# A change to a kernel

A Trainium2 kernel in raw Bass. Each change is traced through the code before it is run; then its result is given, and at the end why.

## The inputs

From the reference program:

~~~python
D_MODEL = 1024
BATCH = 1
SEQ = 256
DEPTH = 2
CHUNK = 64
Q_BLOCK = 128
D_FF = 2816
C_CONV = 512
CONV_WIDTH = 31
N_HEADS = 8
NOPE_DIM = 64
ROPE_DIM = 32
QK_DIM = NOPE_DIM + ROPE_DIM
V_DIM = 64
Q_LORA = 256
KV_LORA = 256
ROPE_THETA = 10000.0
EPS = 1e-6
D_IN = 2 * C_CONV + Q_LORA + KV_LORA + ROPE_DIM + 2 * D_MODEL
kernel_name = 'hybrid_conformer_mla_gated'
_drawn_inputs = setup_inputs
def setup_inputs(seed: int = 0) -> dict:
    key = jax.random.key(seed)
    ks = jax.random.split(key, 32)
    def nrm(k, shape, fan_in):
        return jax.random.normal(k, shape, jnp.float32) * fan_in ** -0.5
    def gain(k, shape):
        return 1.0 + 0.05 * jax.random.normal(k, shape, jnp.float32)
    def small(k, shape, s):
        return s * jax.random.normal(k, shape, jnp.float32)
    x = jax.random.normal(ks[0], (BATCH, SEQ, D_MODEL), jnp.float32)
    offset = jax.random.randint(ks[1], (BATCH, 1), 0, 1024, dtype=jnp.int32)
    positions = offset + jnp.arange(SEQ, dtype=jnp.int32)[None, :]
    return {
        'x': x,
        'positions': positions,
        'ffn1_norm': gain(ks[2], (DEPTH, D_MODEL)),
        'ffn1_w_gate': nrm(ks[3], (DEPTH, D_MODEL, D_FF), D_MODEL),
        'ffn1_w_up': nrm(ks[4], (DEPTH, D_MODEL, D_FF), D_MODEL),
        'ffn1_w_down': nrm(ks[5], (DEPTH, D_FF, D_MODEL), D_FF),
        'mix_norm': gain(ks[6], (DEPTH, D_MODEL)),
        'w_in': nrm(ks[7], (DEPTH, D_MODEL, D_IN), D_MODEL),
        'gate_bias': small(ks[8], (DEPTH, 2, D_MODEL), 0.1),
        'conv_w': nrm(ks[9], (DEPTH, CONV_WIDTH, C_CONV), CONV_WIDTH),
        'conv_b': small(ks[10], (DEPTH, C_CONV), 0.02),
        'conv_ln_g': gain(ks[11], (DEPTH, C_CONV)),
        'conv_ln_b': small(ks[12], (DEPTH, C_CONV), 0.02),
        'w_conv_out': nrm(ks[13], (DEPTH, C_CONV, D_MODEL), C_CONV),
        'cq_norm': gain(ks[14], (DEPTH, Q_LORA)),
        'ckv_norm': gain(ks[15], (DEPTH, KV_LORA)),
        'w_uq': nrm(ks[16], (DEPTH, Q_LORA, N_HEADS * QK_DIM), Q_LORA),
        'w_ukv': nrm(ks[17], (DEPTH, KV_LORA, N_HEADS * (NOPE_DIM + V_DIM)), KV_LORA),
        'q_norm': gain(ks[18], (DEPTH, QK_DIM)),
        'k_norm': gain(ks[19], (DEPTH, QK_DIM)),
        'w_mla_out': nrm(ks[20], (DEPTH, N_HEADS * V_DIM, D_MODEL), N_HEADS * V_DIM),
        'w_out': nrm(ks[21], (DEPTH, D_MODEL, D_MODEL), D_MODEL),
        'ffn2_norm': gain(ks[22], (DEPTH, D_MODEL)),
        'ffn2_w_gate': nrm(ks[23], (DEPTH, D_MODEL, D_FF), D_MODEL),
        'ffn2_w_up': nrm(ks[24], (DEPTH, D_MODEL, D_FF), D_MODEL),
        'ffn2_w_down': nrm(ks[25], (DEPTH, D_FF, D_MODEL), D_FF),
    }
def setup_inputs(seed=0):
    import zlib
    import numpy as np
    out = dict(_drawn_inputs(seed))
    spreads = {}
    factors = {'gate_bias': 3.198,
     'conv_b': 2.993,
     'conv_ln_b': 6.404,
     'cq_norm': 8.0,
     'ckv_norm': 7.192,
     'q_norm': 8.0,
     'k_norm': 8.0}
    for name, (base, spread) in spreads.items():
        noise = np.random.default_rng([zlib.crc32(name.encode()), seed]).standard_normal(out[name].shape)
        drawn = base * np.exp(spread * noise) if base else spread * noise
        out[name] = __import__('jax').numpy.asarray(drawn.astype(out[name].dtype))
    for name, factor in factors.items():
        out[name] = (out[name] * factor).astype(out[name].dtype)
    return out
~~~

## The kernel

This version passes the check below. Parts that the changes do not touch are left out, as marked.

~~~python
from contextlib import ExitStack
import numpy as np
import concourse.bass as bass
from concourse import mybir
ALU = mybir.AluOpType
ACT = mybir.ActivationFunctionType
AX = mybir.AxisListType
F32 = mybir.dt.float32
F32R = mybir.dt.float32r
BF16 = mybir.dt.bfloat16
I32 = mybir.dt.int32
U16 = mybir.dt.uint16
P = 128
DEPTH = 2
D = 1024
SEQ = 256
TT = SEQ // P
# ... lines 18 to 22 left out
CT = C // P
W = 31
H = 8
NOPE, ROPE, VD = 64, 32, 64
# ... lines 27 to 40 left out
U_FFN = 3 * NCH
# ... lines 42 to 44 left out
UM = U_FFN
assert U_LAYER % RING == 0 and U_LAYER % RAW == 0
M_PR, M_C01, M_UQ, M_UKV, M_C23, M_G, M_MLA, M_CO, M_WO = 0, 2, 4, 5, 6, 8, 16, 18, 20
# ... lines 48 to 78 left out
def trunk(nc, a):
    with ExitStack() as ctx:
        def sb(name, shape, dt=F32):
# ... lines 82 to 90 left out
        gThi = sb("gThi", [P, 4, SEQ], F32R)
        gTlo = sb("gTlo", [P, 4, SEQ], F32R)
# ... lines 93 to 96 left out
        vtok = sb("vtok", [P, TT, H, VD])
# ... lines 98 to 100 left out
        pT = sb("pT", [P, 2, 3 * P])
        bias = sb("bias", [P, C])
        mask = sb("mask", [P, SEQ])
        ident = sb("ident", [P, P])
        stats = sb("stats", [P, TT, 6])
# ... lines 106 to 138 left out
        prob = tail.rearrange("p (t k) -> p t k", t=TT)
        ctok = cu[:, :, W - 1:W - 1 + SEQ].rearrange("p (t a) n -> p t a n", t=TT)
        gain_rows = [cacc[0:DEPTH * KD, f, 0:P] for f in range(2)]
        bank = ctx.enter_context(nc.psum_tensor("bank", [P, 8, 512], F32))
# ... lines 143 to 183 left out
        acc_done = sem("acc_done")
# ... lines 185 to 211 left out
        qkt_ready = sem("qkt_ready")
        s_done = sem("s_done")
        max_ready = sem("max_ready")
# ... lines 215 to 217 left out
        pt_done = sem("pt_done")
        pt_ready = sem("pt_ready")
        pv_done = sem("pv_done")
        ot_hi = sem("ot_hi")
        ot_lo = sem("ot_lo")
        tap = sem("tap")
        conv_turned = sem("conv_turned")
        ln_stats = sem("ln_stats")
# ... lines 226 to 235 left out
        co_done = sem("co_done")
# ... lines 237 to 274 left out
        def _(sp):
# ... lines 276 to 279 left out
            def gate_up(l, f, c, c0, h):
                u0 = unit_gu(f, c0, h)
                dst = raw[:, slot(u0, RAW), 0:2048].rearrange("p (k g n) -> p k g n", k=4, g=2)
                rows = slice(4 * h * P, 4 * (h + 1) * P)
# ... lines 284 to 302 left out
            def first_quarter(u, q, landed):
                c, h = u // 2, u % 2
                dst = raw[:, slot(u, RAW), 0:2048].rearrange("p (k g n) -> p k g n", k=4, g=2)
                rows = slice((4 * h + 2 * q) * P, (4 * h + 2 * q + 2) * P)
                sp.wait_ge(wlo_ready, u + 1)
                for g, w in enumerate((wg[0], wu[0])):
                    sp.dma_start(dst[:, 2 * q:2 * q + 2, g, :],
                                 w[0, rows, c * FC:(c + 1) * FC].rearrange("(k p) n -> p k n", p=P)).then_inc(landed, 16)
# ... lines 311 to 377 left out
            for h in range(2):
                sp.wait_ge(last_new, h + 1)
                sp.dma_start(a["out"][0, P:SEQ, h * 512:(h + 1) * 512], x[:, 1, h * 512:(h + 1) * 512]).then_inc(stored, 16)
# ... lines 381 to 383 left out
        def _(pool):
            nc.gpsimd.memset(ident[:, :], 0.0).then_inc(const_ready, 1)
# ... lines 386 to 392 left out
            def norm(l, n):
                for t in range(TT):
                    pool.wait_ge(ms_ready, per_norm(l, n, t))
                    root(rs[:, t:t + 1], ms[:, t:t + 1]).then_inc(rs_ready, 1)
# ... lines 397 to 495 left out
        def _(pe):
# ... lines 497 to 504 left out
            def turn_factors(f):
                n = DEPTH * KD
                pe.wait_ge(fgain_landed[f], 16)
                nc.tensor.transpose(bank[:, f, 0:n], gain_rows[f], ident[0:n, 0:n]).then_inc(fgain_turned, 1)
            def hT(k, t=None):
# ... lines 510 to 515 left out
            def norm(l, n, t):
                if n == 1:
                    pe.wait_ge(h_ready, l * TT + t + 1)
                else:
                    pe.wait_ge(x_new, l * 6 + (n * TT + t + 1))
                for h in range(2):
                    if t:
                        pe.wait_ge(nlo, per_norm_half(l, n, 0, h))
                    for k in range(4):
                        o = (4 * h + k) * P
                        rows = htok[:, t * D + o:t * D + o + P] if n == 1 else x[:, t, o:o + P]
                        ins = nc.tensor.transpose(bank[:, 6 + h, k * P:(k + 1) * P], rows, ident[:, :])
                    ins.then_inc(ntr, 1)
            def ffn(l, f):
# ... lines 530 to 583 left out
                def first_gate_up():
                    for h in range(2):
                        for q in range(2):
# ... lines 587 to 590 left out
                            elif (h, q) == (0, 1):
                                first_turn(1, 1)
                                turn_factors(1)
                            elif (h, q) == (1, 1):
# ... lines 595 to 597 left out
                def second_gate_up(t):
                    for h in range(2):
                        for k in range(4):
                            if t == 0 and k == 0:
                                pe.wait_ge(first_lo, 3 + h)
                            elif t == 0 and k == 2:
                                unit_waits(pe, 0, 2 + h)
                            ins = products(gu_bank(1, t), hT(4 * h + k, t), wt(2 + h, 2048, 4, k, slice(0, 2 * FC)),
# ... lines 606 to 608 left out
                        elif h == 1:
                            ins.then_inc(gu_done, 1)
                def turn(c, t):
                    pe.wait_ge(gu_ready, per_ffn(l, f, c, t))
                    for k in range(2):
                        ins = nc.tensor.transpose(bank[:, 6 + t, k * P:(k + 1) * P], gu[:, t, k * P:(k + 1) * P],
                                                  ident[:, :])
                    ins.then_inc(gtr, 1)
                def down(c, c0, t, last=False, between=None):
# ... lines 618 to 623 left out
                    for k, m in order:
                        if between and (k, m) == (1, 0):
                            between()
# ... lines 627 to 634 left out
                    elif last:
                        ins.then_inc(acc_done, 1)
                def first():
# ... lines 638 to 644 left out
                    else:
                        gate_up(0, 0, 0, between=lambda: norm(l, n, 1))
# ... lines 647 to 654 left out
                def last():
                    c = NCH - 1
                    for t in range(TT):
# ... lines 658 to 661 left out
                        if t == 1 and (l, f) != (DEPTH - 1, 1):
                            pe.wait_ge(glo, per_ffn(l, f, c, 1))
                            norm(l + f, 1 - f, 0)
# ... lines 665 to 672 left out
            def latents_turn(l):
                for j in range(2):
                    pe.wait_ge(pr_norm, l + 1)
                    for k in range(2):
                        for t in range(TT):
                            o = (k * TT + t) * P
                            ins = nc.tensor.transpose(bank[:, 6 + j, o:o + P],
                                                      pr[:, t, (2 * j + k) * P:(2 * j + k + 1) * P], ident[:, :])
                    ins.then_inc(lat_tr, 1)
            def conv_in(l, j, base, b0, between=None):
                for g in range(2):
                    u = UM + base + g
                    unit_waits(pe, l, u)
                    for ct in range(2):
                        if between and (g, ct) == (1, 0):
                            between(l)
                        for k in range(KD):
                            ins = products(bank[:, b0 + g, ct * SEQ:(ct + 1) * SEQ],
                                           wt(u, 2048, KD, k, slice(ct * P, (ct + 1) * P)), hT(k),
                                           start=(k == 0), stop=(k == KD - 1))
                    ins.then_inc(unit_free, 1)
            def head_turn(l, h):
                if h == 0:
                    pe.wait_ge(pool_step, (l + 1) * N_ROT)
                    pe.wait_ge(qk_norm, l + 1)
                else:
                    pe.wait_ge(qkt_ready, l * (2 * H) + 2 * h)
                for j, tok in enumerate((qtok, ktok)):
                    for t in range(TT):
                        o = j * SEQ + t * P
                        ins = nc.tensor.transpose(bank[0:QK, 4, o:o + P], tok[:, t, h, :], ident[:, :])
                ins.then_inc(qkt_done, 1)
            def head_scores(l, h):
                pe.wait_ge(qkt_ready, l * (2 * H) + 2 * h + 2)
                if h:
                    pe.wait_ge(max_ready, l * (2 * H) + 2 * h)
                q = qkT[0:QK, h % 2, :]
                nc.tensor.matmul(bank[:, 5, 0:P], q[:, 0:P], q[:, SEQ:SEQ + P], start=True, stop=True)
                nc.tensor.matmul(bank[:, 5, P:3 * P], q[:, P:2 * P], q[:, SEQ:2 * SEQ], start=True,
# ... lines 712 to 741 stand in the diff
                                           start=(i == 0 and k == 0), stop=(i == units - 1 and k == 1))
                    if t == 1:
                        ins.then_inc(unit_free, 1)
                    elif i == units - 1:
                        ins.then_inc(done, 1)
            def conv_turn(l, t):
# ... lines 748 to 754 stand in the diff
                pe.wait_ge(ln_ready, (l + 1) * TT)
                for ct in range(CT):
                    for t in range(TT):
                        o = (ct % 2) * SEQ + t * P
                        ins = nc.tensor.transpose(bank[:, 6 + ct // 2, o:o + P],
                                                  ctok[:, t, ct // 2, (ct % 2) * P:(ct % 2 + 1) * P], ident[:, :])
                ins.then_inc(ln_turned, 1)
            def mixer(l):
                for t in range(TT):
                    for h in range(2):
                        u = UM + M_PR + h
# ... lines 766 to 768 left out
                        for k in range(4):
                            if (t, h, k) == (0, 1, 2):
                                norm(l, 1, 1)
                            for m in range(2):
                                ins = products(bank[:, 2 * t + m, 0:PR // 2], hT(4 * h + k, t),
# ... lines 774 to 777 left out
                        elif h == 1:
                            ins.then_inc(pr_done, 1)
                conv_in(l, 0, M_C01, 4, between=latents_turn)
                for t in range(TT):
                    if t == 0:
                        unit_waits(pe, l, UM + M_UQ)
                        pe.wait_ge(lat_lo, l * 4 + 2)
                        pe.wait_ge(pr_ready, (l + 1) * 2)
                    for k in range(2):
                        for b, c0, c1 in q_pieces(t):
                            ins = products(b, gT(k, t), wt(UM + M_UQ, 2 * H * QK, 2, k, slice(c0, c1)),
                                           start=(k == 0), stop=(k == 1))
                    ins.then_inc(unit_free if t else q_done, 1)
                for t in range(TT):
                    if t == 0:
                        unit_waits(pe, l, UM + M_UKV)
                        pe.wait_ge(lat_lo, l * 4 + 4)
                        pe.wait_ge(cu_ready, l * 2 + 1)
                    for k in range(2):
                        for m in range(2):
                            ins = products(bank[:, 3 + 2 * t + m, :], gT(2 + k, t),
                                           wt(UM + M_UKV, 2048, 2, k, slice(m * 512, (m + 1) * 512)),
# ... lines 800 to 803 left out
                for u8 in range(8):
                    g, kh = u8 // 2, u8 % 2
                    b0 = 2 if g % 2 == 0 else 0
# ... lines 807 to 817 stand in the diff
                            if g == 1:
                                pe.wait_ge(cu_ready, l * 2 + 2)
                            elif g > 1:
# ... lines 821 to 851 stand in the diff
                def y_turn(t):
                    for h in range(2):
                        pe.wait_ge(y_ready, l * 4 + t * 2 + h + 1)
                        for k in range(4):
                            o = (4 * h + k) * P
                            ins = nc.tensor.transpose(bank[:, 2 * t + h, k * P:(k + 1) * P], gates[:, t, o:o + P],
# ... lines 858 to 869 stand in the diff
            pe.wait_ge(const_ready, 4)
            turn_factors(0)
            keep_busy(1)
# ... lines 873 to 877 left out
        def _(act):
            def split(l, u0, turns=0):
# ... lines 880 to 882 left out
                nc.scalar.activation(whi[:, slot(u0, RING), 0:USED[u0]], raw[:, slot(u0, RAW), 0:USED[u0]],
                                     ACT.Copy).then_inc(whi_ready, 1)
# ... lines 885 to 891 left out
            def first_split(u, q):
# ... lines 893 to 898 left out
                nc.scalar.activation(whi[:, slot(u, RING), cols], raw[:, slot(u, RAW), cols],
                                     ACT.Copy).then_inc(whi_ready if q else first_hi, 1)
            def gained_round(l, n, t, h):
                act.wait_ge(ntr, per_norm_half(l, n, t, h))
                act.wait_ge(fgain_ready, n // 2 + 1)
                for k in range(4 * h, 4 * h + 4):
                    ins = nc.scalar.activation(hThi[:, k, t * P:(t + 1) * P],
                                               bank[:, norm_bank(l, n, t, h), (k - 4 * h) * P:(k - 4 * h + 1) * P],
                                               ACT.Copy,
# ... lines 908 to 911 left out
            def factors(f):
                act.wait_ge(fgain_turned, f + 1)
                nc.scalar.activation(fgain[:, f, :, :].rearrange("p l k -> p (l k)"), bank[:, f, 0:DEPTH * KD],
                                     ACT.Copy).then_inc(fgain_ready, 1)
# ... lines 916 to 921 left out
            def norm_round(l, n, t):
                for h in range(2):
                    act.wait_ge(ntr, per_norm_half(l, n, t, h))
                    nc.scalar.activation(hThi[:, 4 * h:4 * h + 4, t * P:(t + 1) * P],
                                         bank[:, 6 + h, :].rearrange("p (k n) -> p k n", k=4),
                                         ACT.Copy).then_inc(nhi, 1)
            def ffn(l, f):
# ... lines 929 to 937 left out
                def split_planes(c, t):
# ... lines 939 to 942 left out
                    nc.scalar.activation(planes[:, :, :, t, :], words, ACT.Copy).then_inc(planes_ready, 1)
                def round_joined(c, c0):
                    act.wait_ge(joined, per_turn(l, f, c) + 1)
                    if not (isinstance(c, int) and c < 2):
                        unit_released(act, l, c * 3 + UB[f])
                    nc.scalar.activation(gThi[:, (c0 % 2) * 2:(c0 % 2) * 2 + 2, :], g_turned.rearrange("p (k n) -> p k n", k=2),
                                         ACT.Copy).then_inc(ghi, 2)
                def round_gu(c, c0, t):
                    act.wait_ge(gtr, (l * 2 + f) * TT + t + 1)
                    nc.scalar.activation(gThi[:, (c0 % 2) * 2:(c0 % 2) * 2 + 2, t * P:(t + 1) * P],
                                         bank[:, 6 + t, 0:2 * P].rearrange("p (k n) -> p k n", k=2),
                                         ACT.Copy).then_inc(ghi, 1)
# ... lines 955 to 977 left out
                def pair(c, c0, i=0):
# ... lines 979 to 982 left out
                    round_joined(c - 1, c0 - 1)
# ... lines 984 to 990 left out
                    pair(i * 2 + 2, 2, i * 2)
                    pair(i * 2 + 3, 3, i * 2)
                c = NCH - 1
# ... lines 994 to 1001 stand in the diff
                if f == 0:
                    norm_squares(l, 1, 0)
                silu(c, 1)
# ... lines 1005 to 1007 left out
            def mixer(l):
                s = iter(range(UM + LEAD, UM + U_MIX + LEAD))
                def one():
                    split(l, next(s))
                def load_bias(g):
                    act.dma_start(bias[:, :], a["gate_bias"][l, g // 2:g // 2 + 1, (g % 2) * C:(g % 2 + 1) * C]
# ... lines 1014 to 1018 left out
                for t in range(TT):
                    if t == 0:
                        act.wait_ge(pr_done, l + 1)
                    else:
                        unit_released(act, l, UM + M_PR + 1)
                    nc.scalar.activation(krope[:, t, :], bank[:, 2 * t + 1, PR // 2 - ROPE:PR // 2], ACT.Copy)
                    nc.scalar.activation(pr[:, t, :].rearrange("p (m n) -> p m n", m=2),
                                         bank[:, 2 * t:2 * t + 2, 0:PR // 2], ACT.Copy).then_inc(pr_ready, 1)
# ... lines 1027 to 1030 left out
                one()
                one()
                act.wait_ge(vec_landed, (l + 1) * 48)
                for j in range(2):
                    act.wait_ge(lat_tr, l * 2 + j + 1)
                    for k in range(2):
                        nc.scalar.activation(gThi[:, 2 * j + k, :], bank[:, 6 + j, k * SEQ:(k + 1) * SEQ], ACT.Copy,
                                             scale=vec[:, V_CQ + 2 * j + k:V_CQ + 2 * j + k + 1]).then_inc(lat_hi, 1)
                one()
                unit_released(act, l, UM + M_C01 + 1)
                nc.scalar.activation(cacc[:, 0:2, :].rearrange("p c n -> p (c n)"), bank[:, 5, :], ACT.Tanh,
                                     scale=0.5).then_inc(tanh_ready, 1)
                one()
                for t in range(TT):
                    for b, c0, c1 in q_pieces(t):
                        if t == 0 and c0 == 0:
                            act.wait_ge(q_done, l + 1)
                        else:
                            unit_released(act, l, UM + M_UQ)
                        nc.scalar.activation(qtok[:, t, :, :].rearrange("p h d -> p (h d)")[:, c0:c1], b,
                                             ACT.Copy).then_inc(q_ready, 1)
# ... lines 1052 to 1054 left out
                for t in range(TT):
                    if t == 0:
                        act.wait_ge(kv_done, l + 1)
                    else:
                        unit_released(act, l, UM + M_UKV)
                    for m in range(2):
                        kv = bank[:, 3 + 2 * t + m, :].rearrange("p (h d) -> p h d", h=4)
                        nc.scalar.activation(ktok[:, t, 4 * m:4 * m + 4, 0:NOPE], kv[:, :, 0:NOPE],
                                             ACT.Copy).then_inc(kv_ready, 1)
                        nc.scalar.activation(vtok[:, t, 4 * m:4 * m + 4, :], kv[:, :, NOPE:NOPE + VD],
                                             ACT.Copy).then_inc(kv_ready, 1)
                    act.wait_ge(pool_step, l * N_ROT + 7)
                    nc.scalar.activation(ktok[:, t, 1:H, NOPE:QK],
                                         ktok[:, t, 0:1, NOPE:QK].to_broadcast([P, H - 1, ROPE]),
                                         ACT.Copy).then_inc(kr_ready, 1)
# ... lines 1070 to 1077 left out
                one()
                one()
                one()
                unit_released(act, l, UM + M_C23 + 1)
                nc.scalar.activation(cacc[:, 2:4, :].rearrange("p c n -> p (c n)"), bank[:, 1, :], ACT.Tanh,
                                     scale=0.5).then_inc(tanh_ready, 1)
                def head_copy(h):
                    act.wait_ge(qkt_done, l * H + h + 1)
                    for j in range(2):
                        nc.scalar.activation(qkT[0:QK, h % 2, j * SEQ:(j + 1) * SEQ],
                                             bank[0:QK, 4, j * SEQ:(j + 1) * SEQ], ACT.Copy,
                                             scale=vec[0:QK, V_QK + j:V_QK + j + 1]).then_inc(qkt_ready, 1)
                def head_exp(h):
                    act.wait_ge(max_ready, l * (2 * H) + 2 * h + 2)
                    nc.scalar.activation(prob[:, 0, 0:P], prob[:, 0, 0:P], ACT.Exp, bias=neg_max[:, 0:1], scale=-1.0,
                                         accum_out=psum_h[:, 0:1])
                    nc.scalar.activation(prob[:, 1, :], prob[:, 1, :], ACT.Exp, bias=neg_max[:, 1:2], scale=-1.0,
# ... lines 1095 to 1101 stand in the diff
                    nc.scalar.activation(prob[:, 1, :], prob[:, 1, :], ACT.Copy,
                                         scale=rsum[h % 2][:, 1:2]).then_inc(prob_ready, 1)
# ... lines 1104 to 1110 stand in the diff
                        o = gates[:, t, g * C:(g + 1) * C]
                        nc.scalar.activation(o, o, ACT.Tanh, scale=0.5).then_inc(gate_ready, 1)
                    if g < 3:
                        load_bias(g + 1)
                def load_tables(function, column):
# ... lines 1116 to 1139 stand in the diff
                load_tables(ACT.Silu, 89)
                act.wait_ge(ln_turned, l + 1)
                for h in range(2):
                    for ct in (2 * h, 2 * h + 1):
                        nc.scalar.activation(cacc[:, ct, :], bank[:, 6 + h, (ct % 2) * SEQ:(ct % 2 + 1) * SEQ], ACT.Silu,
                                             scale=vec[:, V_LG + ct:V_LG + ct + 1],
                                             bias=vec[:, V_LB + ct:V_LB + ct + 1]).then_inc(act_silu, 1)
                    act.wait_ge(act_silu, l * CT + 2 * h + 2)
                    nc.scalar.activation(hThi[:, 2 * h:2 * h + 2, :], cacc[:, 2 * h:2 * h + 2, :],
                                         ACT.Copy).then_inc(c_hi, 1)
                one()
                one()
                for t in range(TT):
                    for h in range(2):
                        act.wait_ge(yt_done, l * 4 + t * 2 + h + 1)
                        nc.scalar.activation(hThi[:, 4 * h:4 * h + 4, t * P:(t + 1) * P],
                                             bank[:, 2 * t + h, :].rearrange("p (k n) -> p k n", k=4),
                                             ACT.Copy).then_inc(yt_hi, 1)
                    if t == 0:
                        one()
                        one()
# ... lines 1161 to 1166 left out
            for l in range(DEPTH):
# ... lines 1168 to 1180 left out
                for u in range(UM + 2, UM + LEAD):
# ... lines 1182 to 1187 left out
        def _(dve):
# ... lines 1189 to 1194 left out
            def rest(out, in_, hi):
                return nc.vector.tensor_tensor(out, in_, hi.bitcast(F32), ALU.subtract)
# ... lines 1197 to 1207 left out
            def norm_rest(l, n, t):
                for h in range(2):
                    dve.wait_ge(nhi, per_norm_half(l, n, t, h))
                    rest(hTlo[:, 4 * h:4 * h + 4, t * P:(t + 1) * P],
# ... lines 1212 to 1238 left out
            def residual(l, stage, t, b0, u_last):
                if t == 0:
                    dve.wait_ge(acc_done, l * 3 + stage + 1)
# ... lines 1242 to 1246 left out
            def ffn(l, f):
                def mul(c, t):
                    dve.wait_ge(silu_ready, per_ffn(l, f, c, t))
                    if not (isinstance(c, int) and c == 0):
                        dve.wait_ge(planes_ready, (per_turn(l, f, c) - 2) * TT + t + 1)
                    if isinstance(c, int) and c == 0:
                        dve.wait_ge(rs_ready, per_norm(l, 2 * f, t))
                    nc.vector.scalar_tensor_tensor(out=gu[:, t, :], in0=gu_bank(c, t)[:, FC:2 * FC],
                                                   scalar=rs[:, t:t + 1], in1=sgate[:, t, :], op0=ALU.mult,
                                                   op1=ALU.mult).then_inc(gu_ready, 1)
                def rest_gu(c, c0, t):
                    dve.wait_ge(ghi, per_ffn(l, f, c, t))
                    o = gThi[:, (c0 % 2) * 2:(c0 % 2) * 2 + 2, t * P:(t + 1) * P]
                    rest(gTlo[:, (c0 % 2) * 2:(c0 % 2) * 2 + 2, t * P:(t + 1) * P],
# ... lines 1261 to 1265 left out
                def rest_joined(c, c0):
                    dve.wait_ge(ghi, per_ffn(l, f, c, 1))
                    o = slice((c0 % 2) * 2, (c0 % 2) * 2 + 2)
                    rest(gTlo[:, o, :], g_turned.rearrange("p (k n) -> p k n", k=2), gThi[:, o, :]).then_inc(glo, 2)
                def pair(c, c0, i=0):
                    u = UB[f] + 2 + 3 * c0
                    split(l, u, i)
                    mul(c, 0)
# ... lines 1274 to 1276 left out
                    mul(c, 1)
                    split(l, u + 2, i)
                if (l, f) == (0, 0):
# ... lines 1280 to 1284 left out
                    mul(0, 0)
                else:
                    split(l, UB[f] + 2)
                    mul(0, 0)
                    norm_scale(l, 2 * f, 1)
                    split(l, UB[f] + 3)
                mul(0, 1)
                split(l, UB[f] + 4)
                pair(1, 1)
                with dve.Fori(0, (NCH - 3) // 2) as i:
                    pair(i * 2 + 2, 2, i * 2)
                    pair(i * 2 + 3, 3, i * 2)
                c = NCH - 1
# ... lines 1298 to 1306 stand in the diff
                residual(l, 2 * f, 0, 0, UB[f] + U_FFN - 1)
                if f == 0:
                    norm_scale(l, 1, 0)
                    norm_apply(l, 1, 0)
                mul(c, 1)
# ... lines 1312 to 1314 left out
            def mixer(l):
                s = iter(range(UM + LEAD, UM + U_MIX + LEAD))
                done = [0]
                seen = {}
                def one():
                    split(l, next(s))
                def conv(ct, k):
                    half = ct % 2
                    if half in seen:
                        dve.wait_ge(tap, l * N_TAP + seen[half])
                    o = bank[:, 7, half * SEQ:(half + 1) * SEQ]
                    if k == W:
                        ins = nc.vector.tensor_scalar(cacc[:, ct, :], o, 0.5, vec[:, V_CB + ct:V_CB + ct + 1], ALU.mult,
                                                      ALU.add)
                    else:
                        i = cu[:, ct, k:k + SEQ]
                        w = vec[:, V_W + ct * W + k:V_W + ct * W + k + 1]
# ... lines 1332 to 1339 left out
                work = {ct: [(ct, k) for k in range(W + 1)] for ct in range(CT)}
                turn = [0]
                def taps(n):
                    for _ in range(n):
                        now = [w for ct, w in work.items() if w and ct // 2 < len(ready)][:2]
                        if now:
                            conv(*now[turn[0] % len(now)].pop(0))
                            turn[0] += 1
                ready = []
                def conv_gate(j, b0):
                    dve.wait_ge(tanh_ready, l * 2 + j + 1)
                    nc.vector.scalar_tensor_tensor(out=cu[:, 2 * j:2 * j + 2, W - 1:W - 1 + SEQ],
# ... lines 1352 to 1362 left out
                one()
                dve.wait_ge(vec_landed, (l + 1) * 48)
                for j in range(2):
                    dve.wait_ge(lat_hi, l * 4 + 2 * j + 2)
                    for k in range(2):
                        nc.vector.scalar_tensor_tensor(out=gTlo[:, 2 * j + k, :],
                                                       in0=bank[:, 6 + j, k * SEQ:(k + 1) * SEQ],
                                                       scalar=vec[:, V_CQ + 2 * j + k:V_CQ + 2 * j + k + 1],
                                                       in1=gThi[:, 2 * j + k, :].bitcast(F32), op0=ALU.mult,
                                                       op1=ALU.subtract).then_inc(lat_lo, 1)
                one()
                one()
                conv_gate(0, 4)
                dve.wait_ge(lat_lo, (l + 1) * 4)
                one()
                taps(EARLY_TAPS[0])
# ... lines 1379 to 1386 left out
                taps(EARLY_TAPS[1])
                sums(1)
                taps(EARLY_TAPS[2])
# ... lines 1390 to 1394 left out
                one()
# ... lines 1396 to 1399 left out
                def head_max(h):
                    dve.wait_ge(s_done, l * H + h + 1)
                    if h:
                        dve.wait_ge(pt_done, l * H + h)
                    if h == 0:
                        dve.wait_ge(qscale_ready, l + 1)
                    nc.vector.memset(small[:, 94:95], 0.0)
                    nc.vector.tensor_tensor_reduce(out=prob[:, 0, 0:P], in0=bank[:, 5, 0:P], in1=mask[:, P:2 * P],
                                                   scale=neg_qscale[:, h:h + 1], scalar=3e38, op0=ALU.add,
                                                   op1=ALU.min, accum_out=neg_max[:, 0:1]).then_inc(max_ready, 1)
                    nc.vector.tensor_tensor_reduce(out=prob[:, 1, :], in0=bank[:, 5, P:3 * P], in1=mask[:, :],
                                                   scale=neg_qscale[:, H + h:H + h + 1], scalar=3e38, op0=ALU.add,
                                                   op1=ALU.min, accum_out=neg_max[:, 1:2]).then_inc(max_ready, 1)
                def head_sum(h):
                    dve.wait_ge(exp_ready, l * H + h + 1)
                    nc.vector.reciprocal(rsum[h % 2], psum_h).then_inc(rsum_ready, 1)
# ... lines 1416 to 1422 stand in the diff
                            dve.wait_ge(gate_done, l * 4 + g + 1)
                            dve.wait_ge(bias_landed, l * 64 + 16 * (g + 1))
                        else:
# ... lines 1426 to 1453 stand in the diff
                dve.wait_ge(ln_moments, (l + 1) * TT)
                nc.vector.tensor_scalar(ms, moments[:, :, 1], EPS, None, ALU.add).then_inc(lnv_ready, 1)
                gate_bias(3)
                assert done[0] == N_TAP
                def gated(t, half, b0, ready_sem):
                    o = gates[:, t, half * D:(half + 1) * D]
                    nc.vector.scalar_tensor_tensor(out=o, in0=o, scalar=1.0,
                                                   in1=bank[:, b0:b0 + 2, :].rearrange("p b n -> p (b n)"),
# ... lines 1462 to 1468 stand in the diff
                dve.wait_ge(mla_done, l + 1)
                gated(0, 1, 2, ym_ready)
                for h in range(2):
                    dve.wait_ge(c_hi, l * 2 + h + 1)
                    rest(hTlo[:, 2 * h:2 * h + 2, :], cacc[:, 2 * h:2 * h + 2, :],
                         hThi[:, 2 * h:2 * h + 2, :]).then_inc(c_lo, 1)
                nc.vector.memset(small[:, 90:91], 0.0).then_inc(vec_used, 1)
                unit_released(dve, l, UM + M_MLA + 1)
                gated(1, 1, 0, ym_ready)
                assert next(s) == POOL_LATE
                for t in range(TT):
                    if t == 0:
                        dve.wait_ge(co_done, l + 1)
                    else:
                        unit_released(dve, l, UM + M_CO + 1)
# ... lines 1484 to 1492 left out
                    one()
                    for h in range(2):
                        dve.wait_ge(yt_hi, l * 4 + t * 2 + h + 1)
                        rest(hTlo[:, 4 * h:4 * h + 4, t * P:(t + 1) * P],
                             bank[:, 2 * t + h, :].rearrange("p (k n) -> p k n", k=4),
                             hThi[:, 4 * h:4 * h + 4, t * P:(t + 1) * P]).then_inc(yt_lo, 1)
                    if t == 0:
                        one()
                        one()
# ... lines 1502 to 1511 left out
            for l in range(DEPTH):
# ... lines 1513 to 1534 left out
                for u in range(UM + 2, UM + LEAD):
                    split(l, u)
                mixer(l)
                residual(l, 1, 0, 4, UM + U_MIX - 1)
                rest_of(2, 0)
                residual(l, 1, 1, 2, UM + U_MIX - 1)
# ... lines 1541 to 1551 left out
_BIG = ["x", "positions", "ffn1_norm", "ffn1_w_gate", "ffn1_w_up", "ffn1_w_down", "mix_norm", "w_in", "gate_bias",
        "w_conv_out", "w_uq", "w_ukv", "q_norm", "k_norm", "w_mla_out", "w_out", "ffn2_norm", "ffn2_w_gate",
        "ffn2_w_up", "ffn2_w_down"]
def kernel(**inputs):
# ... lines 1556 to 1560 left out
    taps = np.asarray(inputs["conv_w"]).reshape(DEPTH, W, CT, P).transpose(0, 3, 2, 1).reshape(DEPTH, P, CT * W)
    ones = np.ones((DEPTH, P - NOPE), np.float32)
    qk = [np.concatenate([np.asarray(inputs[n])[:, :NOPE], ones], axis=1) for n in ("q_norm", "k_norm")]
    arrays["vec"] = np.ascontiguousarray(np.concatenate(
        [taps] + [tiles(np.asarray(inputs[n])) for n in ("conv_b", "conv_ln_g", "conv_ln_b", "cq_norm", "ckv_norm")]
# ... lines 1566 to 1570 left out
    args["out"] = nc.dram_tensor("out", (1, SEQ, D), F32, kind="ExternalOutput").ap()
# ... lines 1572 to 1574 left out
~~~

## The check

Each version is built for the chip and then run in the instruction-level simulator with its race detector on. The run must end, and the outputs must be finite and agree with the reference within bounds. A version can fail by a data race, a semaphore race, a deadlock, NaN or inf, wrong values, a read of memory that it has not written, or a refusal by the build. The simulator fills memory that was never written with NaN and refuses most reads of bytes that still belong to an earlier tile.

## Change 1, to the kernel above

~~~diff
--- before.py
+++ after.py
@@ -712,30 +712,29 @@
                                  stop=True).then_inc(s_done, 1)
             def head_probs(l, h):
                 pe.wait_ge(prob_ready, l * H + h + 1)
-                pe.wait_ge(qkt_ready, l * (2 * H) + min(2 * h + 4, 2 * H))
                 if h:
                     pe.wait_ge(pt_ready, l * H + h)
-                nc.tensor.transpose(bank[:, 4, 0:P], prob[:, 0, 0:P], ident[:, :])
-                nc.tensor.transpose(bank[:, 4, P:2 * P], prob[:, 1, 0:P], ident[:, :])
-                nc.tensor.transpose(bank[:, 4, 2 * P:3 * P], prob[:, 1, P:2 * P], ident[:, :]).then_inc(pt_done, 1)
+                nc.tensor.transpose(bank[:, 6, 0:P], prob[:, 0, 0:P], ident[:, :])
+                nc.tensor.transpose(bank[:, 6, P:2 * P], prob[:, 1, 0:P], ident[:, :])
+                nc.tensor.transpose(bank[:, 6, 2 * P:3 * P], prob[:, 1, P:2 * P], ident[:, :]).then_inc(pt_done, 1)
             def head_values(l, h):
                 pe.wait_ge(pt_ready, l * H + h + 1)
+                pe.wait_ge(max_ready, l * (2 * H) + min(2 * h + 4, 2 * H))
                 if h:
                     pe.wait_ge(ot_lo, l * H + h)
                 p = pT[:, h % 2, :]
-                n = (h % 2 + 1) * VD
-                v = vtok[:, :, h - h % 2:h + 1, :].rearrange("p t h d -> p t (h d)")
-                nc.tensor.matmul(bank[0:n, 6, 0:2 * P], v[:, 0, :], p[:, 0:2 * P], start=True, stop=False,
-                                 skip_group_check=True)
-                nc.tensor.matmul(bank[0:n, 6, P:2 * P], v[:, 1, :], p[:, 2 * P:3 * P], start=False, stop=True,
-                                 skip_group_check=True).then_inc(pv_done, 1)
+                v = vtok[:, :, h - h % 2:h - h % 2 + 2, :].rearrange("p t h d -> p t (h d)")
+                nc.tensor.matmul(bank[:, 5, 3 * P:4 * P], v[:, 0, :], p[:, 0:P], start=True, stop=True)
+                nc.tensor.matmul(bank[:, 6, 3 * P:4 * P], v[:, 0, :], p[:, P:2 * P], start=True, stop=False)
+                nc.tensor.matmul(bank[:, 6, 3 * P:4 * P], v[:, 1, :], p[:, 2 * P:3 * P], start=False,
+                                 stop=True).then_inc(pv_done, 1)
             def rows_out(l, u, units, lhs, t, b0, done, between={}):
                 for i in range(units):
-                    if i in between:
-                        between[i]()
                     if t == 0:
                         unit_waits(pe, l, u + i)
                     for k in range(2):
+                        if 2 * i + k in between:
+                            between[2 * i + k]()
                         for m in range(2):
                             ins = products(bank[:, b0 + m, :], lhs(2 * i + k, t),
                                            wt(u + i, 2048, 2, k, slice(m * 512, (m + 1) * 512)),
@@ -748,7 +747,7 @@
                 if t == 0:
                     pe.wait_ge(tap, (l + 1) * N_TAP)
                 for ct in range(CT):
-                    ins = nc.tensor.transpose(bank[:, 7 - 2 * t, ct * P:(ct + 1) * P],
+                    ins = nc.tensor.transpose(bank[:, 7 - 3 * t, ct * P:(ct + 1) * P],
                                               cacc[:, ct, t * P:(t + 1) * P], ident[:, :])
                 ins.then_inc(conv_turned, 1)
             def ln_turn(l):
@@ -807,11 +806,11 @@
                     u = UM + M_G + u8
                     if u8 == 0:
                         pe.wait_ge(kv_ready, l * 8 + 8)
-                    else:
-                        head_turn(l, u8)
                     for t in range(TT):
-                        if u8 == 0 and t == 1:
+                        if (u8, t) == (0, 1):
                             head_turn(l, 0)
+                        if (u8, t) == (H - 1, 1):
+                            head_values(l, H - 3)
                         if t == 0:
                             unit_waits(pe, l, u)
                         if kh == 0:
@@ -821,31 +820,35 @@
                                 pe.wait_ge(gate_sum, l * 8 + ((g - 2) * 2 + t + 1))
                         for k in range(4):
                             if (u8, t, k) == (H - 1, 1, 2):
-                                head_values(l, H - 2)
+                                pe.wait_ge(ot_lo, l * H + H - 2)
+                                head_probs(l, H - 2)
+                                head_scores(l, H - 1)
                             ins = products(bank[:, b0 + t, :], hT(4 * kh + k, t), wt(u, 2048, 4, k, slice(0, 512)),
                                            start=(kh == 0 and k == 0), stop=(kh == 1 and k == 3))
                         if t == 1:
                             ins.then_inc(unit_free, 1)
                         elif kh == 1:
                             ins.then_inc(gate_done, 1)
-                        if t == 0 and u8:
+                    if u8 < H - 1:
+                        if u8 > 1:
+                            head_values(l, u8 - 2)
+                        if u8:
                             head_probs(l, u8 - 1)
-                            head_scores(l, u8)
-                        if t == 1:
-                            if u8 == 0:
-                                head_scores(l, 0)
-                            elif u8 < H - 1:
-                                head_values(l, u8 - 1)
-                head_probs(l, H - 1)
+                        head_scores(l, u8)
+                        head_turn(l, u8 + 1)
                 for t in range(TT):
                     conv_turn(l, t)
-                head_values(l, H - 1)
-                def out_half(h):
-                    pe.wait_ge(ot_lo, l * H + 4 * h + 4)
+                head_values(l, H - 2)
+                head_probs(l, H - 1)
+                def outputs(n):
+                    pe.wait_ge(ot_lo, l * H + n)
+                def last_values():
+                    head_values(l, H - 1)
+                    outputs(H - 2)
                 for t in range(TT):
                     pe.wait_ge(gate_sum, l * 8 + (6 if t == 0 else 8))
                     rows_out(l, UM + M_MLA, 2, gT, t, 2 - 2 * t, mla_done,
-                             between={0: lambda: out_half(0), 1: lambda: out_half(1)} if t == 0 else
+                             between={0: lambda: outputs(4), 2: last_values, 3: lambda: outputs(H)} if t == 0 else
                              {0: lambda: ln_turn(l)})
                 def conv_half(h):
                     pe.wait_ge(c_lo, l * 2 + h + 1)
@@ -858,12 +861,12 @@
                                                       ident[:, :])
                         ins.then_inc(yt_done, 1)
                 rows_out(l, UM + M_CO, 2, hT, 0, 4, co_done,
-                         between={0: lambda: conv_half(0), 1: lambda: conv_half(1)})
-                rows_out(l, UM + M_CO, 2, hT, 1, 6, co_done, between={1: lambda: y_turn(0)})
+                         between={0: lambda: conv_half(0), 2: lambda: conv_half(1)})
+                rows_out(l, UM + M_CO, 2, hT, 1, 6, co_done, between={2: lambda: y_turn(0)})
                 pe.wait_ge(yt_lo, l * 4 + 2)
-                rows_out(l, UM + M_WO, 4, hT, 0, 4, acc_done, between={3: lambda: y_turn(1)})
+                rows_out(l, UM + M_WO, 4, hT, 0, 4, acc_done, between={6: lambda: y_turn(1)})
                 pe.wait_ge(yt_lo, l * 4 + 4)
-                rows_out(l, UM + M_WO, 4, hT, 1, 2, acc_done, between={3: lambda: norm(l, 2, 0)})
+                rows_out(l, UM + M_WO, 4, hT, 1, 2, acc_done, between={6: lambda: norm(l, 2, 0)})
             pe.sem_inc(unit_free, RING)
             pe.wait_ge(dve_const, 1)
             keep_busy(4)
@@ -994,8 +997,8 @@
                 final = (l, f) == (DEPTH - 1, 1)
                 after = (l, UB[f] + U_FFN) if f == 0 else (l + 1, 0)
                 split(l, UB[f] + U_FFN - 1)
+                round_joined(c - 1, c - 1)
                 silu(c, 0)
-                round_joined(c - 1, c - 1)
                 round_gu(c, c, 0)
                 if not final:
                     split(*after)
@@ -1095,7 +1098,7 @@
                                          accum_out=psum_h[:, 1:2]).then_inc(exp_ready, 1)
                 def head_probs(h):
                     act.wait_ge(pt_done, l * H + h + 1)
-                    nc.scalar.activation(pT[:, h % 2, :], bank[:, 4, 0:3 * P], ACT.Copy).then_inc(pt_ready, 1)
+                    nc.scalar.activation(pT[:, h % 2, :], bank[:, 6, 0:3 * P], ACT.Copy).then_inc(pt_ready, 1)
                 def head_scale(h):
                     act.wait_ge(rsum_ready, l * H + h + 1)
                     nc.scalar.activation(prob[:, 0, 0:P], prob[:, 0, 0:P], ACT.Copy, scale=rsum[h % 2][:, 0:1])
@@ -1104,7 +1107,8 @@
                 def head_hi(h):
                     act.wait_ge(pv_done, l * H + h + 1)
                     rows = slice(h % 2 * VD, (h % 2 + 1) * VD)
-                    nc.scalar.activation(gThi[rows, h // 2, :], bank[rows, 6, 0:SEQ], ACT.Copy).then_inc(ot_hi, 1)
+                    nc.scalar.activation(gThi[rows, h // 2, :].rearrange("p (t n) -> p t n", t=TT),
+                                         bank[rows, 5:7, 3 * P:4 * P], ACT.Copy).then_inc(ot_hi, 1)
                 def gate_tanh(g):
                     for t in range(TT):
                         act.wait_ge(gate_sum, l * 8 + (g * 2 + t + 1))
@@ -1116,24 +1120,32 @@
                     nc.scalar.activation(small[:, column:column + 1], expo[:, :], function)
                 load_tables(ACT.Exp, 88)
                 head_copy(0)
-                for u8 in range(1, 8):
-                    if u8 == 1:
-                        head_exp(0)
-                        head_scale(0)
-                    head_copy(u8)
-                    if u8 > 1:
-                        head_hi(u8 - 2)
-                    one()
-                    head_probs(u8 - 1)
-                    if u8 % 2 == 0:
-                        gate_tanh(u8 // 2 - 1)
-                    head_exp(u8)
-                    if u8 in (3, 5):
+                for h in range(H - 1):
+                    if h:
+                        head_probs(h - 1)
+                    head_copy(h + 1)
+                    if h == H - 2:
+                        act.wait_ge(max_ready, l * (2 * H) + 2 * h + 2)
+                        head_hi(h - 2)
+                        head_exp(h)
+                        head_scale(h)
+                        head_hi(h - 1)
                         one()
-                    if u8 == H - 1:
-                        head_hi(u8 - 1)
-                    head_scale(u8)
+                    else:
+                        head_exp(h)
+                        if h > 1:
+                            head_hi(h - 2)
+                        one()
+                        head_scale(h)
+                    if h % 2:
+                        gate_tanh(h // 2)
+                    elif h in (2, 4):
+                        one()
+                head_probs(H - 2)
+                head_exp(H - 1)
+                head_scale(H - 1)
                 head_probs(H - 1)
+                head_hi(H - 2)
                 head_hi(H - 1)
                 gate_tanh(3)
                 one()
@@ -1298,9 +1310,9 @@
                 final = (l, f) == (DEPTH - 1, 1)
                 after = (l, UB[f] + U_FFN) if f == 0 else (l + 1, 0)
                 split(l, UB[f] + U_FFN - 1)
-                mul(c, 0)
                 join(c - 1)
                 rest_joined(c - 1, c - 1)
+                mul(c, 0)
                 rest_gu(c, c, 0)
                 if not final:
                     split(*after)
@@ -1416,7 +1428,8 @@
                 def head_rest(h):
                     dve.wait_ge(ot_hi, l * H + h + 1)
                     rows = slice(h % 2 * VD, (h % 2 + 1) * VD)
-                    rest(gTlo[rows, h // 2, :], bank[rows, 6, 0:SEQ], gThi[rows, h // 2, :]).then_inc(ot_lo, 1)
+                    rest(gTlo[rows, h // 2, :].rearrange("p (t n) -> p t n", t=TT), bank[rows, 5:7, 3 * P:4 * P],
+                         gThi[rows, h // 2, :].rearrange("p (t n) -> p t n", t=TT)).then_inc(ot_lo, 1)
                 def gate_bias(g):
                     for t in range(TT):
                         if t == 0:
@@ -1426,28 +1439,33 @@
                             unit_released(dve, l, UM + M_G + 2 * g + 1)
                         nc.vector.tensor_tensor(gates[:, t, g * C:(g + 1) * C], bank[:, (2 if g % 2 == 0 else 0) + t, :],
                                                 bias[:, :], ALU.add).then_inc(gate_sum, 1)
+                taps(8)
+                for h in range(H - 2):
+                    head_max(h)
+                    taps(3)
+                    head_sum(h)
+                    if h > 1:
+                        head_rest(h - 2)
+                    if h % 2:
+                        gate_bias(h // 2)
+                    taps(10)
+                head_max(H - 2)
+                taps(1)
+                head_rest(H - 4)
+                taps(2)
+                head_sum(H - 2)
+                taps(2)
+                head_rest(H - 3)
                 taps(4)
-                head_max(0)
-                taps(2)
-                head_sum(0)
-                for u8 in range(1, 8):
-                    taps(4)
-                    if u8 > 1:
-                        head_rest(u8 - 2)
-                    taps(3)
-                    if u8 % 2 == 0:
-                        gate_bias(u8 // 2 - 1)
-                    head_max(u8)
-                    taps(3 if u8 == H - 1 else 4)
-                    head_sum(u8)
-                    if u8 < H - 1:
-                        taps(3)
-                head_rest(H - 2)
+                head_max(H - 1)
+                taps(3)
+                head_sum(H - 1)
                 taps(CT * W)
                 for t in range(TT):
                     dve.wait_ge(conv_turned, l * TT + t + 1)
-                    nc.vector.bn_stats(out=stats[:, t, :], in_=bank[:, 7 - 2 * t, :]).then_inc(ln_stats, 1)
-                head_rest(H - 1)
+                    nc.vector.bn_stats(out=stats[:, t, :], in_=bank[:, 7 - 3 * t, :]).then_inc(ln_stats, 1)
+                for h in (H - 2, H - 1):
+                    head_rest(h)
                 for t in range(TT):
                     dve.wait_ge(ln_stats, l * TT + t + 1)
                     nc.vector.bn_aggr(out=moments[:, t, :], in_=stats[:, t, :]).then_inc(ln_moments, 1)
@@ -1462,7 +1480,7 @@
                                                    op0=ALU.add, op1=ALU.mult).then_inc(ready_sem, 1)
                 dve.wait_ge(lnr_ready, l + 1)
                 for t in range(TT):
-                    nc.vector.tensor_scalar(ctok[:, t, :, :], bank[:, 7 - 2 * t, :].rearrange("p (a n) -> p a n", a=2),
+                    nc.vector.tensor_scalar(ctok[:, t, :, :], bank[:, 7 - 3 * t, :].rearrange("p (a n) -> p a n", a=2),
                                             moments[:, t, 0:1], rs[:, t:t + 1], ALU.subtract,
                                             ALU.mult).then_inc(ln_ready, 1)
                 dve.wait_ge(gate_ready, (l + 1) * 8)
~~~

### Trace

1. Diff, in order.
- PE `head_probs`: transposes move from bank 4 to bank 6, and the `qkt_ready` wait goes.
- `head_values`: a new `max_ready` wait, 128 output rows, token tile 0 to bank 5 columns 384:512, tile 1 to bank 6 columns 384:512.
- `rows_out`: `between` is keyed by 2*i+k and called after `unit_waits`.
- `conv_turn(1)`: bank 5 to 4.
- Gate loop: heads reordered. Tail: `values(6)`, `probs(7)`, then `values(7)` inside the MLA product. The CO and WO keys are doubled.
- ACT and DVE in the last ffn chunk: joined rounding goes before `silu(c, 0)` and `mul(c, 0)`.
- ACT head order and DVE head order, `head_hi`/`head_rest` on `bank[rows, 5:7, 384:512]`, bn_stats and ctok read bank 4 for t=1.

2. Engine orders.
- PE: u8=0 ends with scores0, turn1; u8=1 with probs0, scores1, turn2; u8=2 with values0, probs1, scores2, turn3; u8=6 with values4, probs5, scores6, turn7. u8=7 has values5 before t=1, then at k=2 a wait ot_lo 6, probs6, scores7. Then conv_turn 0 and 1, values6, probs7, MLA.
- ACT, h=2: probs1, copy3, exp2, hi0, scale2. h=6: probs5, copy7, wait max_ready 14, hi4, exp6, scale6, hi5. Then probs6, exp7, scale7, probs7, hi6, hi7, tanh3.
- DVE: max2, sum2, rest0; max6, rest4, sum6, rest5, max7, sum7, bn_stats, rest6, rest7.

3. Does scores2 write bank 5 while hi0 reads it? The skill's PSUM page makes any two engines in one bank and quadrant an error, whatever the columns. ACT hi0 follows exp2, which waits max_ready 6; max2 waited s_done 3, so scores2 is finished. For hi4, the added wait at 14 covers scores6. For hi5, PE holds at ot_lo 6 before probs6 and scores7. Bank 5 is ordered against PE scores.

4. Does values(h) write bank 5 while max(h+1) reads it? values0 waits max_ready 4, both maxima of head 1. values6 waits 16, values7 min(18,16)=16. Its other earlier readers, hi(h-1) and rest(h-1), are closed by ot_lo h.

5. Bank 6: probs1 follows values0 at once, with hi0 and rest0 still to read. ACT probs1 waits pt_done 2 and precedes hi0, so hi0 starts after probs1 finishes; rest0 waits ot_hi 1. Columns 0:384 and 384:512 are disjoint, so values0's result survives. ACT probs1's read is before values1 by pt_ready 2. In the tail, ACT probs7 waits pt_done 8, hi6 follows it, and values7 waits ot_lo 7. These accesses are ordered.

6. ACT against DVE in banks 5 and 6. max(h+1) follows rest(h-2), which waited hi(h-2); hi(h-2) follows max(h). rest(h-2) against ACT probs(h): pt_done h+1 comes after values(h-1), which waits ot_lo h-1. rest4 against hi5: values5 waits ot_lo 5. Nothing overlaps.

7. Bank 4: turn(h+1) follows scores(h), which waits qkt_ready 2h+2. conv_turn(1) comes after scores7, which waited 16, so ACT's copies are read. Bank 7 is protected by the full tap count. CO t=0 writes banks 4 and 5 after ln_turn's ln_ready wait and after outputs(8). ln_turn writes bank 6 after ot_lo 8.

8. Accumulation: in bank 6, the `start=True, stop=False` matmul and the `start=False, stop=True` one are adjacent. Bank 5 has one closed matmul. Per the PSUM page a start clears bits, not data, so stored scores would survive anyway. Values: p[:,0:P] is query tile 0; P:2P and 2P:3P are tile 1 with key tiles 0 and 1. That matches banks 5 and 6 and t,n. h=7 takes vtok heads 6:8 and rows 64:128, h=6 rows 0:64. vtok is complete by kv_ready 8. Both APs are 64 x 2 x 128, the partition step stays in dim 0, and DVE has only one PSUM input.

9. Buffers: pT[h%2] is rewritten by ACT probs(h) after pt_done h+1, which follows values(h-1) on PE, so values(h-2) has read it. max(h) waits pt_done h, before overwriting prob. qkT copy(h) waits qkt_done h+1, after scores(h-1). neg_max and psum_h keep their chains through prob_ready and rsum_ready.

10. Waiting cycle in heads? At u8=7: values5 needs probs5 on ACT, max6 and rest4; rest4 needs hi4, which needs values4 at u8=6. rest5 needs exp6, scale6, hi5; none needs probs6. gate_bias(0), (1), (2) sit after sums 1, 3, 5, with units u8=1, 3, 5 freed already. tanh(0), (1), (2) follow at ACT h=1, 3, 5, before the next bias is needed. No cycle.

11. Weight splits. Old `one()` count is 7+2=9; new is 7 plus h=2 and 4, also 9. For h below 6, call n=h+1: one number n precedes scale(h), needed only after u8=n's products, no tighter than before. The fourth and seventh ones come after scale2 and scale4. The ninth comes after hi5, before probs6; u8=7 does not need it to reach scores7.

12. values7 now stands behind units M_MLA and M_MLA+1, 16 and 17, whereas ACT's next `one()` is after tanh3, which needs rest7. Is unit 17 split by the ninth one? ACT makes 7 before the heads, starting at LEAD. After heads the printed ones are 1+2+2. The ninth is unit LEAD+15, with LEAD above 2 from the printed range, so unit 17 is split by then. LEAD and Pool's low-part schedule are left out; the printed lines show no block. CO's unit waits before conv_half do not depend on conv_half.

13. MLA keys: 0 waits ot_lo 4 for chunks 0 and 1, 2 gives values7 and ot_lo 6 for chunk 2, 3 waits 8. Each lhs is ready. CO key 2 and WO key 6 are i=1 and i=3 with k=0, the old points.

14. Last ffn chunk: ACT and DVE both move joined work of c-1 ahead. `joined` comes from DVE join(c-1); the printed lines give it no need of silu(c,0) or mul(c,0), and ghi still rises 2 then 1, in the same order. rest_joined waits ghi, after joined. join's body is left out.

15. Taps: 8+6*13+12=98, then `taps(CT * W)` with 124 drains the rest, so the N_TAP assertion holds.

16. Riskiest access: probs(h+1) in bank 6 just after values(h); ACT's pt_done wait before hi(h) closes it. Residual risk is the hidden split lead before values7. The forecast is a pass.

Verdict before the run: it passes the check (chance of passing: 84 in 100).

### Result

The version passed the check. It also gave the right result on a Trainium2 chip.

## Why change 1 passed

A near version failed with a data race:

~~~text
PsumBankConflict: PSUM bank conflict (core 0): PE WRITE(bank) and the earlier DVE READ(bank) both use PSUM bank 5, partitions 0-31, and nothing orders them: the earlier instruction is DVE instruction #195 and engine PE is only synchronized with DVE instructions through #181.
[cut]
~~~

From that version to this one:

~~~diff
--- before.py
+++ after.py
@@ -720,4 +720,5 @@
             def head_values(l, h):
                 pe.wait_ge(pt_ready, l * H + h + 1)
+                pe.wait_ge(max_ready, l * (2 * H) + min(2 * h + 4, 2 * H))
                 if h:
                     pe.wait_ge(ot_lo, l * H + h)
~~~

The tightest place is PSUM bank 5. `head_values` now writes columns 384:512 of the bank whose columns 0:384 hold the scores that `head_max` reads. On PE, values(h) comes after scores(h+1), so DVE may still be reading head h+1's scores. `pt_ready` covers only head h's probabilities. `ot_lo` h covers `head_rest(h - 1)`, which DVE runs after `head_max(h + 1)` for h = 1 to 5, so there it closes the pair too. The open case in the printed order is values(0), which has no `ot_lo` wait. For values(6), `head_rest(5)` stands before `head_max(7)`, so `ot_lo` does not cover it. The `tap` wait in `conv_turn` comes earlier on PE, but whether it covers that maximum rests on left-out lines.

The added `pe.wait_ge(max_ready, l * (2 * H) + min(2 * h + 4, 2 * H))` asks for both maxima of head h+1: 4 for h=0, 16 for h=6 and h=7. Disjoint columns do not help: the Trainium skill's PSUM page makes any two engines in one bank and quadrant at once a collision.

The near version lacks exactly this line, and its run reports a PE write against an earlier DVE read of bank 5, ordered only through #181 and not #195. The message does not name the read. The added line waits only on `max_ready`, which the two reductions of `head_max` raise, and values(0) has no other wait for `head_max(1)`, so a `head_max` read of the next head's scores is the access that the line orders.

The other bank 5 crossings hold too. ACT's `head_hi` comes after the maximum that follows the latest scores, for head 4 through its explicit `max_ready` wait. PE waits `ot_lo` H-2 before scores(7). In the previous kernel `head_values` used bank 6 and this pair did not exist.

The trace in hindsight. Step 4 decided it: it names values(h) against max(h+1) and closes the pair with values 4 and 16, which recount correctly.

A step is false. Step 13 calls CO key 2 and WO key 6 "the old points". The i and k are right, but `between` used to be called before `unit_waits` and is now called after it for t=0, as step 1 itself says.

Step 12 rests on left-out lines for LEAD and Pool's low-part schedule. Step 14 rests on the unseen body of `join`. The pass settles both doubts for the simulator, and the correct chip run shows no hang there.

To carry over. When a matmul output moves into a PSUM bank and quadrant that another engine still reads for the next head, check that the writer is ordered after that read, for example by a wait for that reader's semaphore at the next head's count, even if the columns are disjoint.
